# A change to a kernel

A Trainium2 kernel in raw Bass. Each change is traced through the code before it is run; then its result is given, and at the end why.

## The inputs

From the reference program:

~~~python
D_MODEL = 1024
BATCH = 1
SEQ = 256
DEPTH = 2
N_MIXERS = 2
N_A = (DEPTH + 1) // 2
N_B = DEPTH // 2
EPS = 1e-6
M_HEADS = 8
M_DV = D_MODEL // M_HEADS
M_DK = M_DV // 2
M_CHUNK = 128
GATE_CAP = 15.0
A_IN = 2 * M_HEADS * M_DK + 2 * D_MODEL + 2 * M_HEADS
G_CHUNK = 128
G_FFN = 4 * D_MODEL
G_HALF = G_FFN // 2
G_GROUP = 128
G_GROUPS = G_HALF // G_GROUP
FFN_HIDDEN = 4 * D_MODEL
DEPTH_2 = 1
CHUNK = 64
Q_BLOCK = 128
ATT_HEADS = 8
ATT_HEAD_DIM = 64
ATT_WIDTH = ATT_HEADS * ATT_HEAD_DIM
IDX_HEADS = 8
IDX_DIM = 64
TOPK_MAX = 256
REL_BUCKETS = 32
REL_MAX_DIST = 1024
CONV_CH = 512
CONV_WIDTH = 31
N_BRANCH = 2
PEER_HEADS = 8
N_KEYS = 128
N_EXPERTS = N_KEYS * N_KEYS
PEER_QDIM = 256
PEER_HALF = PEER_QDIM // 2
PEER_TOPK = 16
PEER_TOKEN_BLOCK = 128
PLE_DIM = 256
IN_WIDTHS = (ATT_WIDTH, ATT_WIDTH, ATT_WIDTH, IDX_HEADS * IDX_DIM, IDX_DIM, IDX_HEADS, 2 * CONV_CH, N_BRANCH * D_MODEL)
_drawn_inputs = setup_inputs
def setup_inputs(seed=0):
    out = dict(first_inputs(seed))
    for name, value in second_inputs(seed + 1).items():
        if name != "x":
            out[name + "_2"] = value
    return out
def setup_inputs(seed=0):
    import zlib
    import numpy as np
    out = dict(_drawn_inputs(seed))
    spreads = {}
    factors = {'b_b_in': 3.69,
     'b_ln_b': 4.771,
     'rel_bias_2': 3.916,
     'b_gate_2': 7.805,
     'q_norm_g_2': 6.201,
     'k_norm_g_2': 6.072,
     'conv_b_2': 3.092,
     'conv_ln_b_2': 4.4,
     'ple_norm_g_2': 7.224}
    for name, (base, spread) in spreads.items():
        noise = np.random.default_rng([zlib.crc32(name.encode()), seed]).standard_normal(out[name].shape)
        drawn = base * np.exp(spread * noise) if base else spread * noise
        out[name] = __import__('jax').numpy.asarray(drawn.astype(out[name].dtype))
    for name, factor in factors.items():
        out[name] = (out[name] * factor).astype(out[name].dtype)
    return out
~~~

## The kernel

This version passes the check below. Parts that the changes do not touch are left out, as marked.

~~~python
from contextlib import ExitStack
import concourse.bass as bass
from concourse import mybir
ALU = mybir.AluOpType
ACT = mybir.ActivationFunctionType
F32 = mybir.dt.float32
F32R = mybir.dt.float32r
U32 = mybir.dt.uint32
AX_X = mybir.AxisListType.X
P = 128
TOK = 256
TT = TOK // P
D = 1024
DC = D // P
H = 8
# ... lines 16 to 27 left out
RELS = 384
# ... lines 29 to 32 left out
RING = 4
HALF = 2048
GBUF = 16
HEADS = 2
SLICE = HEADS * PK
# ... lines 38 to 44 stand in the diff
SPLIT = ("a_qk", "a_v", "a_o", "a_out", "up0", "down0", "b_u", "b_v", "b_out", "up1", "down1", "qi", "qkv", "glu",
         "out")
WIDE = ("a_v", "a_o", "a_out", "b_v", "qkv", "out")
LONG = {"down0": 4, "down1": 4, "b_out": 2}
FEWER = {"down0": 2, "down1": 2, "b_out": 2, "att": 2, "conv": 2}
BLOCKS = [(name, FEWER.get(name, n)) for name, n in UNITS]
ADA = {"ada0a": (0, 0), "ada0b": (0, 4), "ada0c": (0, 6), "ada0d": (0, 8), "ada0e": (0, 10), "ada1a": (1, 0),
       "ada1b": (1, 2), "ada1c": (1, 4), "ada1d": (1, 8), "ada1e": (1, 10), "ada1f": (1, 6)}
# ... lines 53 to 58 left out
def starts(table):
    out, at = {}, 0
    for name, n in table:
        out[name] = at
        at += n
    out["end"] = at
# ... lines 65 to 70 stand in the diff
def signal(name, i):
    units = {"down0": 4, "down1": 4, "b_out": 2, "att": 0.5, "conv": 0.5}.get(name, 1)
    halves = int(2 * units * (i + 1))
    if name in SPLIT:
        return "split_used", SPLIT0[name] + halves
    h = 2 * UNIT0[name] + halves - 1
    return f"raw_free{h % RING}", h // RING + 1
# ... lines 78 to 88 left out
def slot_source(wpack, name, j):
# ... lines 90 to 98 left out
    part = slice(j % 2 * HALF // 2, (j % 2 + 1) * HALF // 2)
    return wpack[h:h + step + 1:step, :, part].rearrange("h p n -> p h n")
def bcast(ap, axis, n):
    v = ap.unsqueeze(axis)
    shape = list(v.shape)
    shape[axis] = n
    return v.to_broadcast(shape)
def build(nc, A, out):
    with ExitStack() as ctx:
        sems = {}
        def sem(name):
            if name not in sems:
                sems[name] = ctx.enter_context(nc.semaphore(name))
            return sems[name]
        def sb(name, shape, dt=F32):
            return ctx.enter_context(nc.sbuf_tensor(name, shape, dt))
        ring = sb("ring", [P, RING, HALF])
        modf = sb("mod", [P, 10 * D])
        xs = sb("xs", [P, TT, D])
        with ExitStack() as whole:
            arena = whole.enter_context(nc.sbuf_tensor("arena", [P, 12808], F32))
# ... lines 120 to 127 left out
        ncols = sb("ncols", [P, 7, DC])
        small = sb("small", [P, 1216])
        cB = sb("cB", [P, DC, P])
# ... lines 131 to 134 left out
        ident = consts[:, 0:P]
# ... lines 136 to 140 left out
        def carve(buf, start, dims):
            n = 1
            for d in dims:
                n *= d
            v = buf[:, start:start + n]
            if len(dims) == 2:
                v = v.rearrange("p (a b) -> p a b", a=dims[0])
            elif len(dims) == 3:
                v = v.rearrange("p (a b c) -> p a b c", a=dims[0], b=dims[1])
            elif len(dims) == 4:
                v = v.rearrange("p (a b c d) -> p a b c d", a=dims[0], b=dims[1], c=dims[2])
            return v
# ... lines 153 to 164 left out
        mcol = tiny(2, 4, DC)
        scol = tiny(4, DC)
# ... lines 167 to 197 left out
        qc = carve(arena, 11784, (H, DV))
        hnrow = carve(arena, 10752, (D,))
# ... lines 200 to 205 stand in the diff
        junk = modf[:, 4 * D:5 * D]
        uT = carve(arena, 0, (GG, TOK))
# ... lines 208 to 210 left out
        gain0 = carve(arena, 0, (2, D))
        gain1 = carve(arena, 11264, (D,))
# ... lines 213 to 268 left out
        G = ctx.enter_context(nc.psum_tensor("G", [P, 2, 2, 512], F32))
        T = ctx.enter_context(nc.psum_tensor("T", [P, 2, 512], F32))
        M = ctx.enter_context(nc.psum_tensor("M", [P, 2, 512], F32))
        M8 = M[:, :, :].rearrange("p b (j n) -> p (b j) n", n=P)
        MP = M[:, :, :].rearrange("p b (j n) -> p b j n", n=P)
        raw_full = [sem(f"raw_full{i}") for i in range(RING)]
        raw_free = [sem(f"raw_free{i}") for i in range(RING)]
# ... lines 276 to 279 left out
        m_ready, m_free = sem("m_ready"), sem("m_free")
        block = ctx.enter_context(nc.Block())
        def block_done(eng, name, i):
            what, count = signal(name, i)
            eng.wait_ge(sem(what), count)
            return BLOCK0[name] + i
        def read_out(eng, name, i):
            b = BLOCK0[name] + i
            eng.wait_ge(g_free[b % 2], b // 2 + 1)
        def mod_part(l, m):
            at = m if l == 0 or m < 2 else 4 + m
            return modf[:, at * D:(at + 1) * D]
        def Gc(b):
            return G[:, b, :, :].rearrange("p a (c n) -> p (a c) n", n=TOK)
# ... lines 294 to 296 left out
        def _(sp):
            sp.dma_start(ccol, A["c"]).then_inc(sem("l_c"), 16)
# ... lines 299 to 304 stand in the diff
                    if name in LONG or name in WIDE:
                        dst = dst.rearrange("p (h n) -> p h n", h=2)
                    sp.dma_start(dst, slot_source(A["wpack"], name, j)).then_inc(raw_full[h % RING], 16)
                    if h == 2:
                        sp.dma_start(xs[:, :, :], A["x"].rearrange("(t p) d -> p t d", p=P)).then_inc(sem("x_loaded"), 16)
            for t in range(TT):
                for nb in range(2):
                    n = slice(nb * 512, (nb + 1) * 512)
                    sp.wait_ge(sem("out_done"), 2 * t + nb + 1)
                    sp.dma_start(out[t * P:(t + 1) * P, n], xs[:, t, n]).then_inc(sem("stored"), 16)
            sp.wait_ge(sem("stored"), 64)
        @block.gpsimd
        def _(pool):
# ... lines 318 to 329 stand in the diff
            for dst, name in ((qgain, "q_norm_g"), (kgain, "k_norm_g")):
                load(dst, A[name].partition_broadcast(P), "l_small")
# ... lines 332 to 339 stand in the diff
            pool.wait_ge(m_free, SPARE0["pv1"] + 1)
            for k in range(2):
                load(gain0[:, k, :], A["norm_g"][0, 2 * k + 1].partition_broadcast(P), "l_gain")
            pool.wait_ge(sem("x_ready"), 2)
            load(wsT, A["wsT"], "l_ws")
            load(lng, A["ln_g"].partition_broadcast(P), "l_sgu")
            load(lnb, A["ln_b"].partition_broadcast(P), "l_sgu")
# ... lines 347 to 383 left out
        def _(act):
            n_act = [0]
            def link(ins):
                n_act[0] += 1
                ins.then_inc(sem("act_step"), 1)
                act.wait_ge(sem("act_step"), n_act[0])
            made = [0]
            def split_high(q, raw):
                act.wait_ge(raw_full[raw % RING], 16 * (raw // RING + 1))
                if q >= 2:
                    act.wait_ge(split_used, q - 1)
                nc.scalar.activation(whi[:, q % 2, :], ring[:, raw % RING, :], ACT.Copy).then_inc(hi_done, 1)
# ... lines 396 to 409 left out
            def norm(n):
                if n == 0:
                    act.wait_ge(sem("x_loaded"), 16)
                    act.wait_ge(sem("consts_set"), 2)
                elif n == 5:
                    for i in range(2):
                        read_out(act, "out", i)
                else:
                    split_one(FIRST[n], 0, 0)
                    act.wait_ge(sem("x_ready"), n)
                for t in range(TT):
                    link(nc.scalar.activation(ybuf[:, t, :], xs[:, t, :], ACT.Square, accum_out=ss[:, t:t + 1]))
                nc.scalar.activation(std, ss, ACT.Sqrt, bias=epsc, scale=1.0 / D).then_inc(sem("norm_std"), 1)
                if n == 5:
                    return
                act.wait_ge(sem("norm_rstd"), n + 1)
                for t in range(TT):
                    nc.scalar.activation(ybuf[:, t, :], xs[:, t, :], ACT.Copy,
                                         scale=rstd[:, t:t + 1]).then_inc(sem("norm_xhat"), 1)
                if n == 0:
                    split_one(FIRST[n], 0, 0)
                if n < 5:
                    x_high(f"norm{n}")
                    split_one(FIRST[n], 0, 1)
            def post(name):
                y = ybuf if name == "a_out" else y2
                parts = LONG.get(name, 0)
                for nb in range(2):
                    for j in range(2 * parts * nb + 2, min(2 * parts * (nb + 1) + 2, 4 * parts)):
                        split_one(name, j // 2, j % 2)
                    b = block_done(act, name, nb)
                    nc.scalar.activation(y[:, :, nb * 512:(nb + 1) * 512], G[:, b % 2, :, :],
# ... lines 442 to 449 stand in the diff
                nc.scalar.activation(std, ss, ACT.Sqrt, bias=epsc, scale=1.0 / D).then_inc(sem("post_std"), 1)
            def ffn(f):
                for u in range(8):
                    split(*((f"up{f}", u + 1) if u < 7 else (f"down{f}", 0)))
                    b = block_done(act, f"up{f}", u)
# ... lines 455 to 469 left out
            for n, (dst, scale) in enumerate(((qT, 1.0), (kT, DK ** -0.5))):
                split(("a_qk", "a_v")[n], 1 - n)
                b = block_done(act, "a_qk", n)
                nc.scalar.activation(dst, Gc(b % 2), ACT.Copy, scale=scale).then_inc(g_free[b % 2], 1)
# ... lines 474 to 478 left out
            for nb in range(2):
                b = block_done(act, "a_v", nb)
                nc.scalar.activation(vtok[:, :, 4 * nb:4 * nb + 4, :].rearrange("p t h e -> p t (h e)"),
                                     G[:, b % 2, :, :], ACT.Copy).then_inc(g_free[b % 2], 1)
# ... lines 483 to 520 left out
            for t in range(TT):
                for r in range(2):
                    part = (slice(None), slice(8 * r, 8 * r + 8), slice(t * P, (t + 1) * P))
                    act.wait_ge(sem("gated"), 2 * t + r + 1)
                    nc.scalar.activation(uhT[part], uT[part], ACT.Copy).then_inc(sem("u_high"), 1)
# ... lines 526 to 533 left out
            def rectify(n):
                act.wait_ge(m_ready, SPARE0["dots"] + n + 1)
# ... lines 536 to 550 left out
            for n, dst in enumerate((qtok, ktok, vatt)):
# ... lines 552 to 560 left out
                nc.scalar.activation(dst, G[:, b % 2, :, :], ACT.Copy).then_inc(g_free[b % 2], 1)
# ... lines 562 to 595 left out
            def sub_scores(q):
                t, s = divmod(q, SLICES)
                act.wait_ge(m_ready, SPARE0["psc"] + q + 1)
# ... lines 599 to 621 left out
            def embed_square(t):
                act.wait_ge(sem("x_ready"), 5 + t)
                link(nc.scalar.activation(sig[:, t, :], xs[:, t, :], ACT.Square, accum_out=ss[:, t:t + 1]))
                nc.scalar.activation(std[:, t:t + 1], ss[:, t:t + 1], ACT.Sqrt, bias=epsc,
                                     scale=1.0 / D).then_inc(sem("norm_std"), 1)
# ... lines 627 to 649 left out
        def _(pe):
            def raw(h):
                pe.wait_ge(raw_full[h % RING], 16 * (h // RING + 1))
                return ring[:, h % RING, :].rearrange("p (k n) -> p k n", k=DC)
            def block_free(b):
                if b >= 2:
                    pe.wait_ge(g_free[b % 2], b // 2)
# ... lines 657 to 660 left out
            def wide(b, q, k0, lhs_hi, lhs_lo, first, last):
                wh, wl = [buf[:, q % 2, :].rearrange("p (h k n) -> p h k n", h=2, k=4) for buf in (whi, wlo)]
                for t in range(TT):
                    dst = G[:, b % 2, t, :].rearrange("p (h n) -> p h n", h=2)
                    for n, (lhs, w) in enumerate(((lhs_hi, wh), (lhs_lo, wh), (lhs_hi, wl))):
                        for k in range(4):
                            ins = nc.tensor.matmul(dst, lhs(t, k0 + k), w[:, :, k, :], start=(first and n + k == 0),
                                                   stop=(last and n == 2 and k == 3))
                ins.then_inc(split_used, 1)
            def rows(b, half, w, xT, first=True, last=True):
                for c in range(2):
                    ins = product(G[:, b % 2, half, c * TOK:(c + 1) * TOK], lambda k: w[:, k, c * P:(c + 1) * P],
                                  lambda k: xT[:, k, :], first, last)
# ... lines 674 to 679 stand in the diff
                    dst = G[:, b % 2, half, piece * TOK:(piece + 1) * TOK]
                    part = slice(piece * P, (piece + 1) * P)
                    terms = [(lambda k: wh[:, k, part], lambda k: hTh[:, k, :]),
                             (lambda k: wh[:, k, part], lambda k: hTl[:, k, :]),
                             (lambda k: wl[:, k, part], lambda k: hTh[:, k, :])]
                    for n, (lhs, rhs) in enumerate(terms):
                        ins = product(dst, lhs, rhs, n == 0, n == 2)
                ins.then_inc(split_used, 1)
            def simple(kind, xT, name, n=None, u0=0):
                for i in range(u0, u0 + (n or dict(UNITS)[name])):
                    b = BLOCK0[name] + i
                    block_free(b)
                    for half in range(2):
                        h = 2 * (UNIT0[name] + i) + half
                        if name in SPLIT:
                            pe.wait_ge(raw_free[h % RING], h // RING + 1)
                            q = SPLIT0[name] + 2 * i + half
                            if kind is rows:
                                split_half(b, half, q)
                            else:
                                wide(b, q, 4 * half, lambda t, k: hTh[:, k, t * P:(t + 1) * P],
                                     lambda t, k: hTl[:, k, t * P:(t + 1) * P], half == 0, half == 1)
                        else:
                            kind(b, half, raw(h), xT).then_inc(raw_free[h % RING], 1)
            def x_split(name):
                pe.wait_ge(sem("x_low"), 4 * (X_SPLIT.index(name) + 1))
            def long_sum(name, nb, lhs_hi, lhs_lo, ready):
                b, slots = BLOCK0[name] + nb, 2 * LONG[name]
                block_free(b)
                for s in range(slots):
                    h, q = 2 * UNIT0[name] + nb * slots + s, SPLIT0[name] + nb * slots + s
                    pe.wait_ge(raw_free[h % RING], h // RING + 1)
# ... lines 712 to 732 left out
            def norm(n):
                pe.wait_ge(sem("norm_xhat"), 2 * (n + 1))
                turn_stream(f"norm{n}", ybuf)
            def spare(name, i=0):
# ... lines 737 to 748 stand in the diff
            for t in range(TT):
                for k in range(DC):
                    ins = nc.tensor.matmul(M[:, 0, 16 * t:16 * t + 16], hT[:, k, t * P:(t + 1) * P], wgate[:, k, :],
                                           start=(k == 0), stop=(k == DC - 1))
            ins.then_inc(m_ready, 1)
            x_split("norm0")
            simple(rows, hT, "a_qk", 1)
# ... lines 756 to 760 left out
            ins.then_inc(m_ready, 1)
            simple(rows, hT, "a_qk", 1, 1)
            for t in range(TT):
# ... lines 764 to 769 left out
                ins.then_inc(m_ready, 1)
            simple(wide, hT, "a_v")
            simple(wide, hT, "a_o")
            for i in range(2):
                read_out(pe, "a_qk", i)
            turn("k_tok", 0, [flipped(kT[:, c, 0:P]) for c in range(4)])
            for t in range(TT):
                spare("score", t)
                for h in range(H):
                    r = slice(64 * (h % 2), 64 * (h % 2) + 64)
# ... lines 780 to 786 stand in the diff
            spare("c_loc")
            for c in range(4):
                ins = nc.tensor.matmul(M[:, c // 2, (c % 2) * 256:(c % 2) * 256 + 256], kw[:, c * P:(c + 1) * P],
                                       vtok[:, 0, 2 * c:2 * c + 2, :].rearrange("p h e -> p (h e)"),
                                       start=True, stop=True)
            ins.then_inc(m_ready, 1)
            turn("n_loc", 0, [(lambda dst, c=c: nc.tensor.matmul(dst[:, 0:1], kw[:, c * P:(c + 1) * P], ones[:, 0:1],
# ... lines 794 to 798 left out
            def pv(t):
# ... lines 800 to 804 left out
                ins.then_inc(m_ready, 1)
# ... lines 806 to 808 left out
            for c in range(4):
                ins = nc.tensor.matmul(M[:, c // 2, (c % 2) * 256:(c % 2) * 256 + 256], qT[:, c, P:2 * P], cbd[:, c, :],
                                       start=True, stop=True)
            ins.then_inc(m_ready, 1)
            turned("n_loc", 1)
# ... lines 814 to 825 stand in the diff
                with pe.Fori(0, 4) as i:
                    for u in range(2):
                        pe.wait_ge(g_free[u], i + (b0 + u) // 2)
                        for half in range(2):
                            h = h0 + 2 * u + half
                            pe.wait_ge(raw_free[h % RING], i + (h // RING + 1))
                            split_half(b0 + u, half, q0 + 2 * u + half)
# ... lines 833 to 835 left out
            norm(1)
            ffn(0)
            simple(modulation, cB, "ada1c")
            norm(2)
# ... lines 840 to 846 stand in the diff
                pe.wait_ge(sem("v_normed"), t + 1)
                for r in range(2):
# ... lines 849 to 852 left out
                                               start=True, stop=True)
                    ins.then_inc(m_ready, 1)
# ... lines 855 to 861 stand in the diff
            spare("kiwi")
            pe.wait_ge(sem("l_kiwi"), 16)
            for k in range(DC):
                nc.tensor.matmul(M[:, 0, 0:TOK], wkiwi[:, k, 0:2 * AH], hT[:, k, :], start=(k == 0), stop=(k == DC - 1))
            for t in range(TT):
                for k in range(DC):
                    ins = nc.tensor.matmul(M[:, 1, H * t:H * t + H], hT[:, k, t * P:(t + 1) * P],
                                           wkiwi[:, k, 2 * AH:], start=(k == 0), stop=(k == DC - 1))
            ins.then_inc(m_ready, 1)
            x_split("norm4")
            simple(rows, hT, "qi")
            for i, (t, h0, nh) in enumerate(((0, 0, 8), (1, 0, 4), (1, 4, 4))):
# ... lines 874 to 884 left out
                ins.then_inc(m_ready, 1)
            simple(wide, hT, "qkv", 2, 1)
            pe.wait_ge(sem("l_bgate"), 16)
            def gate_product(nb):
                b = BLOCK0["gates"] + nb
                block_free(b)
                for half in range(2):
                    h, c0 = 2 * (UNIT0["gates"] + nb) + half, 512 * nb + 256 * half
                    w = raw(h)
                    for t in range(TT):
                        dst = G[:, b % 2, t, 256 * half:256 * (half + 1)]
                        nc.tensor.matmul(dst, ones[0:1, :], bgrow[0:1, c0:c0 + 256], start=True, stop=False)
                        ins = product(dst, lambda k: hT[:, k, t * P:(t + 1) * P], lambda k: w[:, k, :], False)
                    ins.then_inc(raw_free[h % RING], 1)
# ... lines 899 to 907 left out
            def logits(i, t, h0, nh):
                spare("logit", i)
                keys = P * (t + 1)
                for h in range(h0, h0 + nh):
                    r = slice(64 * (h % 2), 64 * (h % 2) + 64)
                    s = (h - h0) // 2
                    dst = M[:, h % 2, s * keys:(s + 1) * keys]
# ... lines 915 to 917 left out
                ins.then_inc(m_ready, 1)
# ... lines 919 to 940 left out
            ins.then_inc(m_ready, 1)
# ... lines 942 to 945 left out
            for name, xT in (("att", attT), ("conv", cT)):
# ... lines 947 to 951 left out
                for nb in range(2):
# ... lines 953 to 960 left out
                    ins.then_inc(raw_free[h % RING], 1)
# ... lines 962 to 968 left out
            def sub_scores(q):
# ... lines 970 to 977 left out
                ins.then_inc(m_ready, 1)
            for q in range(STEPS):
                if q >= 2:
                    pe.wait_ge(sem("query_read"), q - 1)
                for half in range(2):
# ... lines 983 to 988 left out
                    ins.then_inc(raw_free[h % RING], 1)
# ... lines 990 to 1013 left out
            def embed_turn(t):
                pe.wait_ge(sem("x_ready"), 5 + t)
                dst = (T[:, :, :], G[:, 1, :, :])[t]
# ... lines 1017 to 1046 left out
        def _(dve):
            V = nc.vector
            n_dve = [0]
            def link(ins):
                n_dve[0] += 1
                ins.then_inc(sem("dve_step"), 1)
                dve.wait_ge(sem("dve_step"), n_dve[0])
# ... lines 1054 to 1057 left out
            def spare_done(name, i=0):
                dve.wait_ge(m_ready, SPARE0[name] + i + 1)
# ... lines 1060 to 1062 left out
            def block_read(ins, name, i):
                ins.then_inc(g_free[(BLOCK0[name] + i) % 2], 1)
            def copies(name, groups):
                for g, dst in enumerate(groups):
                    p = turn_done(name, g)
                    V.tensor_copy(dst, T[:, p, :]).then_inc(t_free[p], 1)
            made = [0]
            def split_low(q, raw):
                dve.wait_ge(hi_done, q + 1)
                V.tensor_tensor(wlo[:, q % 2, :], ring[:, raw % RING, :], whi[:, q % 2, :].bitcast(F32),
                                ALU.subtract).then_inc(raw_free[raw % RING], 1)
# ... lines 1074 to 1090 left out
            def turned_in(name):
                def evac(g):
                    p = turn_done(name, g)
                    V.tensor_copy(hT[:, 2 * g:2 * g + 2, :].rearrange("p c n -> p (c n)"), T[:, p, :]).then_inc(t_free[p], 1)
# ... lines 1095 to 1104 stand in the diff
                    part = mod_part(l, m)[:, k * 512:(k + 1) * 512]
# ... lines 1106 to 1117 stand in the diff
            def gain_row(l, half):
                dve.wait_ge(sem("l_gain"), 32 + 16 * l * (half + 1))
                part = mod_part(l, 3 * half + 2)
                V.tensor_tensor(part, part, gain0[:, half, :] if l == 0 else gain1, ALU.mult).then_inc(sem("gains"), 1)
                dve.wait_ge(sem("gains"), 2 * l + half + 1)
            def norm(n, filler=None):
                def reciprocal():
                    dve.wait_ge(sem("norm_std"), n + 1)
                    V.reciprocal(rstd, std).then_inc(sem("norm_rstd"), 1)
# ... lines 1127 to 1135 stand in the diff
                    p = turn_done(f"norm{n}", g)
                    for c in (2 * g, 2 * g + 1):
                        src = T[:, p, (c % 2) * TOK:(c % 2 + 1) * TOK]
                        if n < 4:
                            ins = V.tensor_scalar(hT[:, c, :], src, scol[:, n, c:c + 1],
                                                  mcol[:, n // 2, 2 * (n % 2), c:c + 1], ALU.mult, ALU.add)
                        else:
                            ins = V.tensor_scalar(hT[:, c, :], src, ncols[:, n, c:c + 1], None, ALU.mult)
                    ins.then_inc(t_free[p], 1)
                if n < 5:
                    x_parts(f"norm{n}", evac)
                    if n == 0:
                        split_one(FIRST[n], 0, 0)
                    split_one(FIRST[n], 0, 1)
                else:
                    for g in range(4):
                        evac(g)
                    reciprocal()
            def post(p):
                l, half = p // 2, p % 2
# ... lines 1156 to 1166 left out
            def squares(f):
                for u in range(8):
                    sq, part = fsq[:, u % 2, :, :], slice(4 * u, 4 * u + 4)
# ... lines 1170 to 1173 left out
                    V.tensor_tensor(flT[:, part, :], sq, fhT[:, part, :].bitcast(F32), ALU.subtract).then_inc(sem("f_low"), 1)
            def long_lows(name, j0, j1):
                for j in range(j0, j1):
                    split_one(name, j // 2, j % 2)
            V.memset(epsc, EPS).then_inc(sem("consts_set"), 1)
            V.memset(onec, 1.0).then_inc(sem("consts_set"), 1)
            V.memset(ones[:, :], 1.0).then_inc(sem("ones_set"), 1)
            link(V.memset(mprev[:, 0, :], 0.0))
# ... lines 1182 to 1198 stand in the diff
                                       ALU.add), "gates")
            dve.wait_ge(sem("gth"), 1)
            link(V.tensor_scalar(gii, gth[:, :, 0:H], CAP, None, ALU.mult))
            dve.wait_ge(sem("glf"), 1)
            V.tensor_scalar(glf, glf, -1.0, None, ALU.mult).then_inc(sem("logf"), 1)
            split("a_qk", 1)
# ... lines 1205 to 1207 left out
            for t in range(TT):
                V.tensor_tensor(diag[:, t, :, :], bcast(ident, 1, H), bcast(gr[:, t, :], 2, P), ALU.mult).then_inc(sem("diag"), 1)
# ... lines 1210 to 1237 left out
            V.tensor_tensor(kw.rearrange("p (h d) -> p h d", h=H), T[:, p, :].rearrange("p (h d) -> p h d", h=H),
                            bcast(wgt, 2, DK), ALU.mult).then_inc(t_free[p], 1)
            for t in range(TT):
                spare_done("score", t)
                dve.wait_ge(sem("decay"), H * (t + 1))
# ... lines 1243 to 1249 stand in the diff
            spare_read(V.tensor_copy(cbd[DK:P, :, DV:], m4[DK:P, :, DV:]), "c_loc")
            p = turn_done("n_loc", 0)
# ... lines 1252 to 1255 left out
            modulations("ada0e")
# ... lines 1257 to 1274 left out
            for t in range(TT):
                link(V.tensor_tensor(decT[:, t, :, :], dec[:, t, :, :], dec[:, t, :, :], ALU.mult))
                link(V.tensor_reduce(ssn[:, t, :], decT[:, t, :, :], AX_X, ALU.add))
                V.scalar_tensor_tensor(out=ssd[:, t, :], in0=ssn[:, t, :], scalar=1.0 / DV, in1=dabs[:, t, :],
                                       op0=ALU.mult, op1=ALU.mult).then_inc(sem("ssd"), 1)
            for t in range(TT):
                dve.wait_ge(sem("hroot"), t + 1)
                link(V.reciprocal(hfac[:, t, :], hroot[:, t, :]))
                link(V.tensor_tensor(hfac[:, t, :], hfac[:, t, :], dinv[:, t, :], ALU.mult))
# ... lines 1284 to 1310 stand in the diff
            V.tensor_tensor(wsT, wsT, bcast(upper, 1, GG), ALU.mult).then_inc(sem("ws_masked"), 1)
            for u in (1, 2, 3):
# ... lines 1313 to 1323 left out
            for t in range(TT):
# ... lines 1325 to 1327 left out
                dve.wait_ge(sem("ln_std"), t + 1)
                link(V.reciprocal(lnr[:, t:t + 1], lnstd[:, t:t + 1]))
                v = vsg[:, t, :]
# ... lines 1331 to 1337 stand in the diff
                for r in range(2):
                    spare_done("sv", 2 * t + r)
                    spare_read(V.tensor_tensor(svb, M8, bsrow[:, 8 * r:8 * r + 8, :], ALU.add), "sv", 2 * t + r)
# ... lines 1341 to 1343 left out
                for r in range(2):
                    c = slice(8 * r, 8 * r + 8)
                    part = (slice(None), c, slice(t * P, (t + 1) * P))
                    dve.wait_ge(sem("u_high"), 2 * t + r + 1)
                    V.tensor_tensor(ulT[t][:, c, :], uT[part], uhT[part].bitcast(F32),
                                    ALU.subtract).then_inc(sem("u_low"), 1)
# ... lines 1350 to 1356 stand in the diff
            post(2)
            norm(3, "ada1f")
            squares(1)
            long_lows("down1", 2, 16)
            post(3)
            norm(4)
# ... lines 1363 to 1401 left out
            for a, (src, gain) in enumerate(((qtok, qgain), (ktok, kgain))):
# ... lines 1403 to 1406 left out
                V.tensor_reduce(qss[:, a, :, :], qsq.rearrange("p t (h d) -> p t h d", h=H), AX_X, ALU.add).then_inc(sem("qss"), 1)
                dve.wait_ge(sem("qss"), a + 1)
            dve.wait_ge(sem("l_small"), 80)
            for a, (src, gain) in enumerate(((qtok, qgain), (ktok, kgain))):
# ... lines 1411 to 1416 left out
                V.tensor_tensor(v, v, bcast(gain, 1, TT * H), ALU.mult).then_inc(sem("qk_normed"), 1)
# ... lines 1418 to 1436 left out
            def normalise(t):
# ... lines 1438 to 1440 left out
                V.tensor_tensor(v, v, bcast(lrec[:, t, :], 2, P * (t + 1)), ALU.mult).then_inc(sem("probs_normed"), 1)
# ... lines 1442 to 1474 left out
            for t in range(TT):
# ... lines 1476 to 1482 left out
                V.tensor_tensor(v, v, clnb, ALU.add).then_inc(sem("cln"), 1)
# ... lines 1484 to 1499 left out
            for nb in range(2):
                y = ybuf[:, :, nb * 512:(nb + 1) * 512]
                V.tensor_tensor(y, y, gates[:, :, D + nb * 512:D + (nb + 1) * 512], ALU.add).then_inc(sem("mixed_c"), 1)
# ... lines 1503 to 1550 left out
            def choose(q, part):
# ... lines 1552 to 1559 left out
                else:
# ... lines 1561 to 1563 left out
                    V.scalar_tensor_tensor(out=eidx[:, t, s * SLICE:(s + 1) * SLICE],
                                           in0=i12[:, 0, h, :].rearrange("p h k -> p (h k)"), scalar=float(NKEYS),
                                           in1=i12[:, 1, h, :].rearrange("p h k -> p (h k)"),
                                           op0=ALU.mult, op1=ALU.add).then_inc(sem("eidx_ready"), 1)
# ... lines 1568 to 1598 left out
            def peer_done(t):
# ... lines 1600 to 1604 left out
                V.tensor_tensor(x, x, M[:, :, :], ALU.add).then_inc(sem("x_ready"), 1)
# ... lines 1606 to 1616 left out
            def embed_add(t):
                dve.wait_ge(sem("proj_done"), t + 1)
                for nb in range(2):
                    n = slice(nb * 512, (nb + 1) * 512)
                    dve.wait_ge(sem("ple_sig"), 2 * t + nb + 1)
                    V.tensor_tensor(sig[:, t, n], G[:, 0, nb, :], sig[:, t, n], ALU.mult).then_inc(sem("proj_read"), 1)
                    dve.wait_ge(sem("proj_read"), 2 * t + nb + 1)
                    V.tensor_tensor(xs[:, t, n], xs[:, t, n], sig[:, t, n], ALU.add).then_inc(sem("out_done"), 1)
# ... lines 1625 to 1651 left out
def kernel(**inputs):
# ... lines 1653 to 1687 left out
    onehot = (np.arange(32)[:, None] == bucket[None, :]).astype(np.float32)
# ... lines 1689 to 1709 left out
    A = {k: nc.dram_tensor(f"in_{k}", a.shape, F32, kind="ExternalInput").ap() for k, a in given.items()}
# ... lines 1711 to 1714 left out
~~~

## The check

Each version is built for the chip and then run in the instruction-level simulator with its race detector on. The run must end, and the outputs must be finite and agree with the reference within bounds. A version can fail by a data race, a semaphore race, a deadlock, NaN or inf, wrong values, a read of memory that it has not written, or a refusal by the build. The simulator fills memory that was never written with NaN and refuses most reads of bytes that still belong to an earlier tile.

## Change 1, to the kernel above

~~~diff
--- before.py
+++ after.py
@@ -38,7 +38,7 @@
 SLICES = H // HEADS
 STEPS = TT * SLICES
 DIAGS = 8
-UNITS = [("ada0a", 4), ("ada0b", 2), ("a_qk", 2), ("a_v", 2), ("a_o", 2), ("ada0c", 2), ("ada0d", 2),
+UNITS = [("ada0a", 4), ("a_qk", 2), ("a_v", 2), ("a_o", 2), ("ada0b", 2), ("ada0c", 2), ("ada0d", 2),
          ("ada0e", 2), ("ada1a", 2), ("a_out", 2), ("ada1b", 2), ("up0", 8), ("down0", 8), ("ada1c", 2), ("b_u", 4),
          ("b_v", 4), ("ada1d", 2), ("ada1e", 2), ("b_out", 4), ("ada1f", 2), ("up1", 8), ("down1", 8), ("qi", 1),
          ("glu", 2), ("qkv", 3), ("gates", 4), ("att", 1), ("conv", 1), ("out", 2), ("peer_q", 8), ("ple", 2)]
@@ -65,6 +65,8 @@
     return out
 UNIT0, BLOCK0, TURN0, SPARE0 = starts(UNITS), starts(BLOCKS), starts(TURNS), starts(SPARES)
 SPLIT0 = starts([(name, 2 * n * (name in SPLIT)) for name, n in UNITS])
+COLUMNS = ("ada0a", "ada0c", "ada0d", "ada1a", "ada1b", "ada1d", "ada1f")
+PAIRED = [2 * (UNIT0[name] + i) for name, n in UNITS if name in COLUMNS for i in range(n)]
 FIRST = ("a_qk", "up0", "b_u", "up1", "qi")
 RAW_OF = [2 * UNIT0[name] + i for name, n in UNITS if name in SPLIT for i in range(2 * n)]
 X_SPLIT = ["norm0", "mix_a", "norm1", "norm2", "norm3", "norm4", "mix_c"]
@@ -200,6 +202,10 @@
         relwork = carve(arena, 11784, (RELS,))
         onehot = carve(arena, 12168, (RELS,))[0:32, :]
         relb = carve(arena, 12552, (H,))[0:32, :]
+        brows = modf[0:8 * DC, 7 * D:7 * D + P]
+        bcol = carve(modf, 7 * D + P, (2, 4, DC))
+        eye32 = carve(modf, 7 * D + 2 * P, (32,))
+        picked = carve(modf, 7 * D + 3 * P, (4, 32))
         fhT, flT = [carve(buf, 0, (FF // P, TOK)) for buf in (fh, fl)]
         fsq = carve(modf, 2 * D, (2, 4, TOK))
         y2 = carve(modf, 2 * D, (TT, D))
@@ -299,6 +305,9 @@
             for name, n in UNITS:
                 for j in range(2 * n):
                     h = 2 * UNIT0[name] + j
+                    if h >= RING and h - RING in PAIRED:
+                        sp.wait_ge(raw_free[(h + 1) % RING], h // RING)
+                        sp.sem_inc(raw_free[h % RING], 1)
                     if h >= RING:
                         sp.wait_ge(raw_free[h % RING], h // RING)
                     dst = ring[:, h % RING, :]
@@ -318,12 +327,15 @@
             def load(dst, src, name):
                 pool.dma_start(dst, src).then_inc(sem(name), 16)
             load(consts[:, :], A["consts"], "l_consts")
-            load(modf[:, 0:2 * D], A["ada_b"][0, 0:2 * D].partition_broadcast(P), "l_mod0a")
+            for l in range(2):
+                for k in range(2):
+                    r = 2 * DC * (2 * l + k)
+                    load(brows[r:r + 2 * DC, :], A["ada_b"][l, 3 * k * D:(3 * k + 2) * D].rearrange("(c p) -> c p", p=P),
+                         "l_brows")
             load(ncols[:, :, :], A["ncols"], "l_ncols")
             load(onehot[:, :], A["onehot"], "l_rel")
             load(relb[:, :], A["rel_bias"], "l_rel")
             read_out(pool, "ada0a", 1)
-            load(modf[:, 2 * D:6 * D], A["ada_b"][0, 2 * D:].partition_broadcast(P), "l_mod0")
             load(wgate[:, :, :], A["wgate"], "l_wgate")
             load(bif[:, :], A["b_if"].partition_broadcast(P), "l_bif")
             load(hnrow, A["hnorm_g"].partition_broadcast(P), "l_hnorm")
@@ -332,8 +344,9 @@
             for dst, name in ((cwcol, "conv_w"), (cbcol, "conv_b"), (bucol, "bu")):
                 load(dst, A[name], "l_small")
             pool.wait_ge(sem("columns0"), 1)
-            load(modf[:, 0:2 * D], A["ada_b"][1, 0:2 * D].partition_broadcast(P), "l_mod1")
-            load(modf[:, 6 * D:], A["ada_b"][1, 2 * D:].partition_broadcast(P), "l_mod1")
+            for l in range(2):
+                for m in (2, 5):
+                    load(mod_part(l, m), A["ada_b"][l, m * D:(m + 1) * D].partition_broadcast(P), f"l_mod{l}")
             pool.wait_ge(m_free, SPARE0["rel"] + 1)
             pool.dma_start(rel_dram, relwork[0:H, :]).then_inc(sem("rel_out"), 16)
             pool.wait_ge(sem("rel_out"), 16)
@@ -442,8 +455,6 @@
                                          ACT.Copy).then_inc(g_free[b % 2], 1)
                 for nb in range(2):
                     read_out(act, name, nb)
-                if name == "down0":
-                    act.wait_ge(sem("columns1"), 1)
                 for t in range(TT):
                     spare = hT[:, 4 * t:4 * t + 4, :].rearrange("p a b -> p (a b)") if name == "a_out" else junk
                     link(nc.scalar.activation(spare, y[:, t, :], ACT.Square, accum_out=ss[:, t:t + 1]))
@@ -674,6 +685,20 @@
                 return ins
             def modulation(b, half, w, xT):
                 return product(G[:, b % 2, 0, half * 256:(half + 1) * 256], lambda k: xT[:, k, :], lambda k: w[:, k, :])
+            def modulation_columns(name):
+                for i in range(dict(UNITS)[name]):
+                    b, h = BLOCK0[name] + i, 2 * (UNIT0[name] + i)
+                    block_free(b)
+                    for half in range(2):
+                        raw(h + half)
+                    s = h % RING
+                    w = ring[:, s:s + 2, :].rearrange("p s (k c n) -> p s k c n", k=DC, c=2)
+                    for k in range(DC):
+                        for j in range(4):
+                            r = slice(32 * j, 32 * j + 32)
+                            dst = G[r, b % 2, 0, 0:P].rearrange("p (s c n) -> p s c n", s=2, c=2)
+                            ins = nc.tensor.matmul(dst, cB[:, k, 0:32], w[:, :, k, :, r], start=(k == 0), stop=(k == DC - 1))
+                    ins.then_inc(raw_free[(h + 1) % RING], 1)
             def split_half(b, half, q):
                 wh, wl = [buf[:, q % 2, :].rearrange("p (k n) -> p k n", k=DC) for buf in (whi, wlo)]
                 for piece in range(2):
@@ -737,12 +762,13 @@
                 n = SPARE0[name] + i
                 if n >= 1:
                     pe.wait_ge(m_free, n)
+            pe.wait_ge(sem("l_rel"), 32)
+            pe.wait_ge(sem("l_consts"), 16)
+            pe.wait_ge(sem("l_brows"), 64)
+            nc.tensor.matmul(M[0:H, 0, 0:RELS], relb[:, :], onehot[:, :], start=True, stop=True)
+            nc.tensor.transpose(M[:, 1, 0:8 * DC], brows, ident[0:8 * DC, 0:8 * DC]).then_inc(m_ready, 1)
             pe.wait_ge(sem("cB"), 1)
-            simple(modulation, cB, "ada0a")
-            pe.wait_ge(sem("l_rel"), 32)
-            nc.tensor.matmul(M[0:H, 0, 0:RELS], relb[:, :], onehot[:, :], start=True, stop=True).then_inc(m_ready, 1)
-            simple(modulation, cB, "ada0b")
-            pe.wait_ge(sem("l_consts"), 16)
+            modulation_columns("ada0a")
             norm(0)
             spare("gates")
             pe.wait_ge(sem("l_wgate"), 16)
@@ -780,7 +806,11 @@
                     ins = nc.tensor.matmul(MP[:, h % 2, h // 2, :], qT[r, h // 2, t * P:(t + 1) * P],
                                            kT[r, h // 2, t * P:(t + 1) * P], start=True, stop=True)
                 ins.then_inc(m_ready, 1)
-                simple(modulation, cB, ("ada0c", "ada0d")[t])
+                if t == 0:
+                    simple(modulation, cB, "ada0b")
+                else:
+                    modulation_columns("ada0c")
+                    modulation_columns("ada0d")
             for i in range(2):
                 read_out(pe, "a_v", i)
             turned("k_tok", 1)
@@ -814,12 +844,12 @@
             turn("qn", 0, [(lambda dst, c=c: nc.tensor.matmul(dst[:, 0:2], qT[:, c, P:2 * P], nbd[:, c, :],
                                                               start=True, stop=True)) for c in range(4)])
             pv(1)
-            simple(modulation, cB, "ada1a")
+            modulation_columns("ada1a")
             pe.wait_ge(sem("mixed_a"), 2)
             turn_stream("mix_a", ybuf)
             x_split("mix_a")
             simple(wide, hT, "a_out")
-            simple(modulation, cB, "ada1b")
+            modulation_columns("ada1b")
             def ffn(f):
                 x_split(f"norm{2 * f + 1}")
                 h0, q0, b0 = 2 * UNIT0[f"up{f}"], SPLIT0[f"up{f}"], BLOCK0[f"up{f}"]
@@ -840,7 +870,7 @@
             x_split("norm2")
             simple(rows, hT, "b_u")
             simple(wide, hT, "b_v")
-            simple(modulation, cB, "ada1d")
+            modulation_columns("ada1d")
             simple(modulation, cB, "ada1e")
             pe.wait_ge(sem("ws_masked"), 1)
             for t in range(TT):
@@ -855,7 +885,7 @@
             for nb in range(2):
                 long_sum("b_out", nb, lambda t, k: uhT[:, k, t * P:(t + 1) * P], lambda t, k: ulT[t][:, k, :],
                          lambda s: pe.wait_ge(sem("u_low"), 4))
-            simple(modulation, cB, "ada1f")
+            modulation_columns("ada1f")
             norm(3)
             ffn(1)
             norm(4)
@@ -1095,10 +1125,7 @@
                 x_parts(name, evac)
             def modulations(name):
                 l, first = ADA[name]
-                if name == "ada0a":
-                    dve.wait_ge(sem("l_mod0a"), 16)
-                else:
-                    dve.wait_ge(sem(f"l_mod{l}"), 16 + 16 * l)
+                dve.wait_ge(sem(f"l_mod{l}"), 32)
                 for i in range(dict(UNITS)[name]):
                     b = block_done(dve, name, i)
                     m, k = (first + i) // 2, (first + i) % 2
@@ -1106,12 +1133,17 @@
                     block_read(V.tensor_tensor(part, part, G[:, b % 2, 0, :], ALU.add), name, i)
                 for i in range(dict(UNITS)[name]):
                     read_out(dve, name, i)
-            def column(l, m, k):
-                work = carve(modf, 4 * D, (DC, P)) if (l, k) in ((1, 0), (1, 1)) else carve(
-                    arena, 8192 if (l, k) < (0, 2) else 10240, (DC, P))
-                link(V.tensor_tensor(work, mod_part(l, m).rearrange("p (c n) -> p c n", n=P),
-                                     bcast(ident, 1, DC), ALU.mult))
-                link(V.tensor_reduce(mcol[:, l, k, :], work, AX_X, ALU.add))
+            def columns(name):
+                l, first = ADA[name]
+                for i in range(dict(UNITS)[name]):
+                    b = block_done(dve, name, i)
+                    m, half = (first + i) // 2, (first + i) % 2
+                    part = mcol[:, l, m - m // 3, 4 * half:4 * half + 4]
+                    block_read(V.tensor_tensor(picked, G[:, b % 2, 0, 0:P].rearrange("p (c n) -> p c n", c=4),
+                                               bcast(eye32, 1, 4), ALU.mult), name, i)
+                    read_out(dve, name, i)
+                    link(V.tensor_reduce(part, picked, AX_X, ALU.add))
+                    link(V.tensor_tensor(part, part, bcol[:, l, m - m // 3, 4 * half:4 * half + 4], ALU.add))
             def scale_column(l, half):
                 link(V.scalar_tensor_tensor(out=scol[:, 2 * l + half, :], in0=mcol[:, l, 2 * half + 1, :], scalar=1.0,
                                             in1=ncols[:, 2 * l + half, :], op0=ALU.add, op1=ALU.mult))
@@ -1127,9 +1159,7 @@
                 if n < 5:
                     reciprocal()
                 if filler:
-                    modulations(filler)
-                if n == 3:
-                    column(1, 3, 2)
+                    (modulations if filler == "ada1c" else columns)(filler)
                 if 0 < n < 5:
                     split_one(FIRST[n], 0, 0)
                 def evac(g):
@@ -1182,17 +1212,17 @@
             dve.wait_ge(sem("csig"), 1)
             link(V.tensor_tensor(cact, ccol, csig, ALU.mult))
             V.tensor_copy(cB[:, :, :], bcast(cact, 2, P)).then_inc(sem("cB"), 1)
-            modulations("ada0a")
             dve.wait_ge(sem("l_consts"), 16)
             dve.wait_ge(sem("l_ncols"), 16)
+            link(V.tensor_reduce(eye32, ident.rearrange("p (g i) -> p i g", g=4), AX_X, ALU.add))
             spare_done("rel")
+            link(V.tensor_copy(bcol.rearrange("p l m c -> p (l m c)"), M[:, 1, 0:8 * DC]))
             spare_read(V.tensor_copy(relwork[0:H, :], M[0:H, 0, 0:RELS]), "rel")
-            column(0, 0, 0)
-            column(0, 1, 1)
+            columns("ada0a")
             V.scalar_tensor_tensor(out=scol[:, 0, :], in0=mcol[:, 0, 1, :], scalar=1.0, in1=ncols[:, 0, :],
                                    op0=ALU.add, op1=ALU.mult).then_inc(sem("columns0"), 1)
             dve.wait_ge(sem("columns0"), 1)
-            norm(0, "ada0b")
+            norm(0)
             dve.wait_ge(sem("l_bif"), 16)
             spare_done("gates")
             spare_read(V.tensor_tensor(gin, M[:, 0, 0:32].rearrange("p (t n) -> p t n", t=TT), bcast(bif[:, :], 1, TT),
@@ -1243,7 +1273,11 @@
                 d = par(dec[:, t, :, :])
                 spare_read(V.tensor_tensor(d, MP, d, ALU.mult), "score", t)
                 link(V.tensor_reduce(rsum[:, t, :], dec[:, t, :, :], AX_X, ALU.add))
-                modulations(("ada0c", "ada0d")[t])
+                if t == 0:
+                    modulations("ada0b")
+                else:
+                    columns("ada0c")
+                    columns("ada0d")
             spare_done("c_loc")
             m4 = M[:, :, :].rearrange("p b (c n) -> p (b c) n", n=2 * DV)
             link(V.tensor_copy(cbd[0:DK, :, 0:DV], m4[0:DK, :, 0:DV]))
@@ -1284,27 +1318,19 @@
                 link(V.tensor_tensor(dec[:, t, :, :], dec[:, t, :, :], bcast(hfac[:, t, :], 2, DV), ALU.mult))
                 V.tensor_tensor(ybuf[:, t, :], dec[:, t, :, :].rearrange("p h n -> p (h n)"), osig[:, t, :],
                                 ALU.mult).then_inc(sem("mixed_a"), 1)
-            modulations("ada1a")
+            columns("ada1a")
             split_one("a_out", 0, 0)
             turned_in("mix_a")
             split_one("a_out", 0, 1)
             split("a_out", 1)
-            column(0, 3, 2)
-            column(0, 4, 3)
             scale_column(0, 1)
             gain_row(0, 0)
             gain_row(0, 1)
             post(0)
             norm(1, "ada1b")
             squares(0)
-            long_lows("down0", 2, 4)
-            column(1, 0, 0)
-            long_lows("down0", 4, 6)
-            column(1, 1, 1)
-            V.scalar_tensor_tensor(out=scol[:, 2, :], in0=mcol[:, 1, 1, :], scalar=1.0, in1=ncols[:, 2, :],
-                                   op0=ALU.add, op1=ALU.mult).then_inc(sem("columns1"), 1)
-            dve.wait_ge(sem("columns1"), 1)
-            long_lows("down0", 6, 16)
+            long_lows("down0", 2, 16)
+            scale_column(1, 0)
             post(1)
             norm(2, "ada1c")
             dve.wait_ge(sem("l_ws"), 16)
@@ -1331,7 +1357,7 @@
                 link(V.tensor_scalar(v, v, mv[:, t, 0:1], lnr[:, t:t + 1], ALU.subtract, ALU.mult))
                 link(V.tensor_tensor(v, v, lng, ALU.mult))
                 V.tensor_tensor(v, v, lnb, ALU.add).then_inc(sem("v_normed"), 1)
-                modulations(("ada1d", "ada1e")[t])
+                (columns, modulations)[t](("ada1d", "ada1e")[t])
             for i in range(4):
                 read_out(dve, "b_u", i)
             for t in range(TT):
@@ -1350,7 +1376,6 @@
                 split_one("b_out", 0, t)
             gain_row(1, 0)
             long_lows("b_out", 2, 4)
-            column(1, 4, 3)
             scale_column(1, 1)
             long_lows("b_out", 4, 8)
             gain_row(1, 1)
~~~

### Trace

Step 1, inventory.
- UNITS: "ada0b" moves behind "a_o". This shifts UNIT0/BLOCK0 of a_qk, a_v and a_o. COLUMNS and PAIRED are new (even halves of column units).
- Carves in modf: brows (partitions 0-63, 7D..7D+128), bcol (7D+128..+192), eye32 (7D+256..+288), picked (7D+384..+512).
- SP: for a paired predecessor, one wait on the partner's raw_free and a `sem_inc`.
- Pool: four brows loads; gate bias loads only for m=2 and m=5.
- ACT: the columns1 wait goes.
- PE: `modulation_columns` into G; rel matmul and a transpose into M first; fillers reordered.
- DVE: `columns` replaces `column`; bcol and eye32 are made; scale columns are regrouped.

Step 2, unit order. Halves are now ada0a 0-7, a_qk 8-11, a_v 12-15, a_o 16-19, ada0b 20-23, ada0c 24-27, ada0d 28-31, ada0e 32-35, ada1a 36-39, a_out 40-43. Printed PE order is ada0a, norm(0), a_qk, a_v, a_o, then ada0b after score 0, and ada0c and ada0d after score 1. The orders agree. Units before up0 still sum to 24, and a_qk's first block goes from 6 to 4, so parity holds and the loop constants in `ffn` stand. How the host fills wpack is left out; `slot_source` receives the name and j.

Step 3, ring semaphores. Can the even slot be overwritten early? PE waits both raw_full values and signals only `raw_free[(h + 1) % RING]`, on the last matmul. First trip: load h=4 has predecessor 0 in PAIRED. SP waits raw_free[1] >= 1 (half 1, thus both), increments raw_free[0] to 1, then passes its own wait. Load 5 waits raw_free[1] >= 1. For h=6: wait raw_free[3] >= 1, raw_free[2] becomes 1. For h=8: raw_free[1] >= 2, raw_free[0] becomes 2. Middle: h=40, predecessor 36, partner 37, count 37//4+1 = 10 = 40//4. For h=4q+2 the partner is 4(q-1)+3, count q. The formula is exact. Matmuls complete in program order (the Trainium skill, TensorE), so the last increment covers all 32 reads.

Step 4, can different increments satisfy one raw_free wait? Slot 0 takes increments from SP, PE and DVE, but each half's increment follows its load, and that load follows the preceding count. Half 8's split_low can raise raw_free[0] to 3 only after SP raised it to 2. After ada0b (20-23, `simple`), h=24 is not treated as paired, and PE itself gives both increments. No double count. `signal` for whole units names the odd half, which PE increments: ada0a i=0 gives h=1, count 1. The last column unit, ada1f, has many later loads, so its even increments are issued.

Step 5, the matmuls. `w` is ring[:, s:s+2] with s 0 or 2, since h is even; 2048 = 8·2·128. The moving operand w[:, :, k, :, r] is [128, 2, 2, 32], 128 columns. Stationary cB[:, k, 0:32] is [128, 32], output 32 partitions at 0, 32, 64 or 96, all legal column tiles. Four groups are open together in one bank: does j=1's start clear j=0's sum? By the Trainium skill's PSUM page the zero region is bank × written quadrants; each j owns one quadrant, so the sums survive. All four have the same full-height row tile, so the row-tile collision does not apply.

Step 6, values. Partition p=32j+i holds columns s·256+c·128+32j+n of the unit. eye32 sums ident over four groups of 32, so eye32[p, n] is 1 where n = p%32. picked reduced over n gives column (2s+c)·128+p, chunk 4·half+2s+c. ada0a: i=0..3 gives m=0,0,1,1 and halves 0,1,0,1. m - m//3 maps 0,1,3,4 to 0,1,2,3. ada0c (first 6) is m=3, ada0d m=4, ada1a 0, ada1b 1, ada1d 4, ada1f 3. Remaining modulations: ada0b and ada1c m=2, ada0e and ada1e m=5, exactly the bias rows loaded. mcol is fully written before each scale column and each evac: norm(1) after ada0c/d, norm(2) after ada1a/b, norm(3) after ada1d and filler ada1f.

Step 7, bias columns. Each load has 2048 values as 16 rows of 128, at r = 0, 16, 32, 48; row 16(2l+k)+8m'+c equals bcol's flat index. All 64 rows are written, and PE waits l_brows 64. Transposing [64, 128] with a [64, 64] identity fills M[:, 1, 0:64]. The rel matmul goes to bank 0, so its 32-row tile and the transpose's tile never share a bank. One m_ready on the transpose covers both. DVE copies bank 1 with `link`, then its relwork read frees M; spare("gates") waits for that.

Step 8, DVE hazards in `columns`. The product increments g_free and `read_out(dve, name, i)` waits for it before picked is reduced; the reduce and add are linked, so the next trip's picked write is ordered. eye32 and bcol are linked earlier. Only one PSUM input per instruction. G's next use waits for `g_free`, in `block_free` or in the loop of `ffn`.

Step 9, memory overlap. Do the gate loads hit the scratch? mod_part(0,2)=2D, (0,5)=5D, (1,2)=6D, (1,5)=9D; scratch sits in 7D..7D+512, formerly the home of mod (1,3), live until norm(3), as bcol and picked are now. Before columns0 that range was unused by printed code; carves in left-out lines cannot be checked. fsq and y2 (2D..4D) overwrite (0,2) only after post(0), which was so before. junk (4D..5D) was `column`'s work for layer 1; that work is gone, so the removed columns1 wait guarded nothing else printed.

Step 10, waits and deadlock. l_mod0 now counts two loads and the wait is 32; l_mod1 likewise. Pool reaches those loads after columns0, which DVE signals after ada0a, before needing them for ada0b. PE's opening waits concern loads queued ahead of pool's `read_out(pool, "ada0a", 1)`, so no cycle forms. DVE waits for rel before ada0a, and PE issues in that order. In the score loop PE does score 0, ada0b, score 1, ada0c, ada0d; DVE reads score 0, ada0b, score 1, ada0c, ada0d. ada0c's third-next block waits only on reads DVE reaches. norm(1) to norm(3) fillers match PE's order.

Step 11, weighing. No fault is met on the printed lines. The riskiest access is SP's reload of an even paired slot, closed by `sp.wait_ge(raw_free[(h + 1) % RING], h // RING)`; next is the four-group bank, closed by quadrant separation. Residual doubt lies in left-out modf carves, host packing and the builder's acceptance of `sem_inc`. The forecast is that the version should pass.

Verdict before the run: it passes the check (chance of passing: 80 in 100).

### Result

The version passed the check. It also gave the right result on a Trainium2 chip.

## Why change 1 passed

A near version deadlocked:

~~~text
DeadlockException: Deadlock detected!
simulate(): machine quiescent with 19 timeline(s) still parked — deadlock:
  core 0 I-2600: parked on SemWait { wait: SyncWait { sync_type: semaphore, id: 171, ant_name: Some("norm_rstd"), wait_mode: sem_ge_imm, wait_value: Some(1), wait_reg: None }, receive_overhead_ns: 8 }
  core 0 I-3964: parked on SemWait { wait: SyncWait { sync_type: semaphore, id: 110, ant_name: Some("g_free0"), wait_mode: sem_ge_imm, wait_value: Some(1), wait_reg: None }, receive_overhead_ns: 12 }
[cut]
~~~

From that version to this one:

~~~diff
--- before.py
+++ after.py
@@ -763,6 +763,4 @@
                 if n >= 1:
                     pe.wait_ge(m_free, n)
-            pe.wait_ge(sem("cB"), 1)
-            modulation_columns("ada0a")
             pe.wait_ge(sem("l_rel"), 32)
             pe.wait_ge(sem("l_consts"), 16)
@@ -770,4 +768,6 @@
             nc.tensor.matmul(M[0:H, 0, 0:RELS], relb[:, :], onehot[:, :], start=True, stop=True)
             nc.tensor.transpose(M[:, 1, 0:8 * DC], brows, ident[0:8 * DC, 0:8 * DC]).then_inc(m_ready, 1)
+            pe.wait_ge(sem("cB"), 1)
+            modulation_columns("ada0a")
             norm(0)
             spare("gates")
~~~

The easiest place to break is the start, where PE and DVE must agree on whether the rel work or `ada0a` comes first. DVE runs `spare_done("rel")`, a wait on `m_ready`, before `columns("ada0a")`, and only `columns` frees the G blocks of `ada0a`. `ada0a` has 4 blocks and G holds 2, so `block_free` for block 2 waits for `g_free[0]` to reach 1.

This version issues the rel matmul and the transpose, with its `.then_inc(m_ready, 1)`, before `modulation_columns("ada0a")`. DVE can therefore pass its wait and free the blocks.

The near version put `modulation_columns("ada0a")` first. PE stopped at block 2, with the `m_ready` increment still behind it on the same queue, while DVE waited for that increment. The message shows `g_free0` parked at `wait_value: Some(1)`, which fits block 2. The `norm_rstd` wait at 1 is likely ACT, downstream of the stopped DVE. The DVE wait itself is not in the part of the message shown.

The deciding rule comes from the code: each engine's waits must be reachable in the order of its own stream.

The trace in hindsight. The deciding step is 10: "DVE waits for rel before ada0a, and PE issues in that order." It closes the cycle that stopped the near version, though without counting that block 2 needs `g_free[0]` at 1.

Step 9 errs in "`column`'s work for layer 1": only k 0 and 1 used modf at 4D; k 2 and 3 used arena at 10240.

Step 10's "third-next block" is wrong: block b+2 waits for block b's read.

Neither changes the conclusion. Steps 2 and 9 left host packing and unseen modf carves open, and step 11 the acceptance of `sem_inc`; the pass settles these for the checked run, and the chip's right result agrees.

To carry over. When a change makes a reader wait for one result before freeing double-buffered blocks, check that the producer issues that result before it needs its third block.
